# A change to a kernel

A Trainium2 kernel in raw Bass. Each change is traced through the code before it is run; then its result is given, and at the end why.

## The inputs

From the reference program:

~~~python
D_MODEL = 1024
BATCH = 1
SEQ = 1024
DEPTH = 2
DEC_BATCH = 8
DEC_SEQ = 4
PAST_LEN = 1024
PAGE_SIZE = 128
N_EVEN = (DEPTH + 1) // 2
N_ODD = DEPTH // 2
A_HEADS = 4
A_HEAD_DIM = D_MODEL // 8
A_WIDTH = A_HEADS * A_HEAD_DIM
A_CHUNK = 128
B_HEADS = 4
B_HEAD_DIM = D_MODEL // 8
B_WIDTH = B_HEADS * B_HEAD_DIM
B_CHUNK = 64
C_HEADS = 16
C_HEAD_DIM = D_MODEL // C_HEADS
C_WIDTH = C_HEADS * C_HEAD_DIM
C_QBLOCK = 128
C_BIAS_INIT = -7.0
FFN_HIDDEN = -(-8 * D_MODEL // (3 * 256)) * 256
DN_ALPHA = (2 * DEPTH) ** 0.25
DN_BETA = (8 * DEPTH) ** -0.25
LN_EPS = 1e-5
RMS_EPS = 1e-6
AB_SPLITS = [A_WIDTH, 2 * A_WIDTH, 2 * A_WIDTH + B_WIDTH, 2 * A_WIDTH + 2 * B_WIDTH, 2 * A_WIDTH + 3 * B_WIDTH]
AB_IN = 2 * A_WIDTH + 4 * B_WIDTH
kernel_name = 'hybrid_gmlp_hgrn2_stickbreak_step'
_drawn_inputs = setup_inputs
def setup_inputs(seed: int = 0) -> dict:
    key = jax.random.key(seed)
    ks = jax.random.split(key, 24)
    f32 = jnp.float32
    n = lambda i, shape: jax.random.normal(ks[i], shape, f32)
    n_pages = PAST_LEN // PAGE_SIZE
    n_pool = (DEC_BATCH * n_pages * 5) // 4
    page_table = jax.random.permutation(ks[5], n_pool)[:DEC_BATCH * n_pages].reshape(DEC_BATCH, n_pages).astype(jnp.int32)
    return {
        'x_prompt': n(0, (BATCH, SEQ, D_MODEL)),
        'x_sample': n(1, (DEC_BATCH, DEC_SEQ, D_MODEL)),
        'state_b': n(2, (N_EVEN, DEC_BATCH, B_HEADS, B_HEAD_DIM, B_HEAD_DIM)),
        'cache_k': n(3, (N_ODD, n_pool, PAGE_SIZE, C_HEADS, C_HEAD_DIM)),
        'cache_v': n(4, (N_ODD, n_pool, PAGE_SIZE, C_HEADS, C_HEAD_DIM)),
        'page_table': page_table,
        'ab_w_in': n(6, (N_EVEN, D_MODEL, AB_IN)) * D_MODEL ** -0.5,
        'ab_w_out': n(7, (N_EVEN, A_WIDTH + B_WIDTH, D_MODEL)) * ((A_WIDTH + B_WIDTH) ** -0.5 * DN_BETA),
        'a_w_s': n(8, (N_EVEN, A_HEADS, A_CHUNK, A_CHUNK)) * A_CHUNK ** -0.5,
        'a_b_s': 1.0 + 0.1 * n(9, (N_EVEN, A_HEADS, A_CHUNK)),
        'a_ln_g': 1.0 + 0.1 * n(10, (N_EVEN, A_WIDTH)),
        'a_ln_b': 0.1 * n(11, (N_EVEN, A_WIDTH)),
        'b_lb_logits': 0.5 * n(12, (DEPTH + 1, B_WIDTH)),
        'b_norm_g': 1.0 + 0.1 * n(13, (N_EVEN, B_HEAD_DIM)),
        'c_w_in': n(14, (N_ODD, D_MODEL, 3 * C_WIDTH)) * D_MODEL ** -0.5,
        'c_w_out': n(15, (N_ODD, C_WIDTH, D_MODEL)) * (C_WIDTH ** -0.5 * DN_BETA),
        'c_logit_bias': C_BIAS_INIT + 0.3 * n(23, (N_ODD, C_HEADS)),
        'ln1_g': 1.0 + 0.1 * n(16, (DEPTH, D_MODEL)),
        'ln1_b': 0.1 * n(17, (DEPTH, D_MODEL)),
        'ln2_g': 1.0 + 0.1 * n(18, (DEPTH, D_MODEL)),
        'ln2_b': 0.1 * n(19, (DEPTH, D_MODEL)),
        'ffn_w_gate': n(20, (DEPTH, D_MODEL, FFN_HIDDEN)) * D_MODEL ** -0.5,
        'ffn_w_up': n(21, (DEPTH, D_MODEL, FFN_HIDDEN)) * D_MODEL ** -0.5,
        'ffn_w_down': n(22, (DEPTH, FFN_HIDDEN, D_MODEL)) * (FFN_HIDDEN ** -0.5 * DN_BETA),
    }
def setup_inputs(seed=0):
    import zlib
    import numpy as np
    out = dict(_drawn_inputs(seed))
    spreads = {}
    factors = {'cache_k': 4.111, 'cache_v': 3.335, 'a_b_s': 2.845, 'b_norm_g': 3.702, 'c_logit_bias': 8.0}
    for name, (base, spread) in spreads.items():
        noise = np.random.default_rng([zlib.crc32(name.encode()), seed]).standard_normal(out[name].shape)
        drawn = base * np.exp(spread * noise) if base else spread * noise
        out[name] = jnp.asarray(drawn.astype(out[name].dtype))
    for name, factor in factors.items():
        out[name] = (out[name] * factor).astype(out[name].dtype)
    return out
~~~

## The kernel

This version passes the check below. Parts that the changes do not touch are left out, as marked.

~~~python
from contextlib import ExitStack
import concourse.bass as bass
from concourse import mybir
F32 = mybir.dt.float32
F32R = mybir.dt.float32r
I32 = mybir.dt.int32
ALU = mybir.AluOpType
ACT = mybir.ActivationFunctionType
AX = mybir.AxisListType.X
P = 128
D = 1024
KD = D // P
SEQ = 1024
DEC = 8
DQ = 4
NS = DEC * DQ
T = SEQ + NS
NP = SEQ // P
CW = T // 3
CH = [slice(c * CW, (c + 1) * CW) for c in range(3)]
HB = 4
FFN = 2816
NF = FFN // P
GROUPS = [(0, 8), (8, 8), (16, 6)]
PAGES = 8
NPAIR = 8
LEVELS = [64, 32, 16, 8, 4, 2, 1]
LAYERS = 2
ALPHA = 4.0 ** 0.25
LN_EPS = 1e-5
RMS_EPS = 1e-6
MASKED = -30000.0
ZCAP = 40.0
AB_TILES = 6 * HB
TB = {"ab": 0, "about": AB_TILES}
# ... lines 36 to 47 left out
N_TILES = _n
SLOT_LOADS = {}
# ... lines 50 to 52 left out
def hybrid_step(nc, x_prompt, x_sample, state_b, cache_k, cache_v, page_table, ab_w_in, ab_w_out, a_w_s, a_b_s,
# ... lines 54 to 57 left out
    with ctx:
        def sem(name):
            return ctx.enter_context(nc.semaphore(name))
        def place(stack, name, shape, dt=F32):
            return stack.enter_context(nc.sbuf_tensor(name, shape, dt))
        XH = place(ctx, "XH", [P, KD, T], F32R)
        XL = place(ctx, "XL", [P, KD, T], F32R)
        R = place(ctx, "R", [P, KD, T])
        RAW = [place(ctx, f"RAW{s}", [P, KD, P]) for s in range(2)]
        WH = [place(ctx, f"WH{s}", [P, KD, P], F32R) for s in range(2)]
        WL = [place(ctx, f"WL{s}", [P, KD, P], F32R) for s in range(2)]
# ... lines 69 to 80 left out
        with ExitStack() as s:
# ... lines 82 to 86 left out
            WT = place(s, "WT", [P, HB, P])
            WS = place(s, "WS", [NS, HB, NS])
# ... lines 89 to 92 left out
            U = place(s, "U", [P, T])
            V = place(s, "V", [P, T])
            VT = place(s, "VT", [P, NP + 1, P])
            Q = place(s, "Q", [P, T])
            K = place(s, "K", [P, T])
            G = place(s, "G", [P, T])
            EX = [place(s, f"EX{i}", [P, T]) for i in range(2)]
            VB = place(s, "VB", [P, NP + 1, P])
            SGG = place(s, "SGG", [P, T])
            SC = place(s, "SC", [P, NP + 1, P])
            KT = place(s, "KT", [P, NP + 1, P])
            SS = place(s, "SS", [P, NP, P])
            S0 = place(s, "S0", [P, DEC, P])
            DG = place(s, "DG", [P, 2, 8])
# ... lines 107 to 109 left out
        VX = V[0:NS, 0:DEC * P].rearrange("p (n v) -> p n v", n=DEC)
        XS = U[0:NS, 0:D]
        with ExitStack() as s:
            QH, QL, KH, KL = (place(s, n, [P, T], F32R) for n in ("QH", "QL", "KH", "KL"))
            KF = place(s, "KF", [P, T])
            VI = place(s, "VI", [P, T])
            KTOK = place(s, "KTOK", [P, NP + 1, P])
            VTOK = place(s, "VTOK", [P, NP + 1, P])
            Z = [place(s, f"Z{i}", [P, 512]) for i in range(4)]
            E = [place(s, f"E{i}", [P, 512]) for i in range(2)]
            SPH = [place(s, f"SPH{i}", [P, 512], F32R) for i in range(2)]
            SPL = [place(s, f"SPL{i}", [P, 512], F32R) for i in range(2)]
            KP = [place(s, f"KP{i}", [P, PAGES, P]) for i in range(2)]
            VP = [place(s, f"VP{i}", [P, PAGES, P]) for i in range(2)]
            KTP = [place(s, f"KTP{i}", [P, 512]) for i in range(2)]
            DZ = place(s, "DZ", [P, DEC, PAGES, 2, DQ])
            DE = place(s, "DE", [P, DEC, PAGES, 2, DQ])
            DSUF = place(s, "DSUF", [P, DEC, PAGES, 2 * DQ])
            QD = place(s, "QD", [P, DEC, 2, DQ])
            NZ = place(s, "NZ", [NS, DEC, 2, DQ])
            NE = place(s, "NE", [NS, DEC, 2, DQ])
# ... lines 131 to 134 left out
        with ExitStack() as s:
            HH = place(s, "HH", [P, KD, T], F32R)
            HL = place(s, "HL", [P, KD, T], F32R)
            SG = [place(s, f"SG{i}", [P, CW]) for i in range(3)]
            HF = [place(s, f"HF{i}", [P, CW]) for i in range(3)]
        with ExitStack() as s:
            SQ = [place(s, f"SQ{i}", [P, KD, CW]) for i in range(2)]
            LS = place(s, "LS", [P, T])
            RS = place(s, "RS", [P, T])
            YT = [place(s, f"YT{i}", [P, D]) for i in range(2)]
        banks = [ctx.enter_context(nc.psum_tensor(f"bank{i}", [P, 512], F32)) for i in range(8)]
        w_raw = [sem(f"w_raw{s}") for s in range(2)]
        w_split = sem("w_split")
        d_mm = sem("d_mm")
        d_ev = sem("d_ev")
# ... lines 150 to 173 left out
        lev_read = sem("lev_read")
        sc_zero = sem("sc_zero")
        vi_tr = sem("vi_tr")
        vb_ready = sem("vb_ready")
        vx_ready = sem("vx_ready")
        kt_tr = sem("kt_tr")
# ... lines 180 to 184 left out
        o_mm = sem("o_mm")
# ... lines 186 to 188 left out
        rms_std = sem("rms_std")
        o_own = sem("o_own")
        b_done = sem("b_done")
# ... lines 192 to 201 left out
        ab_out = sem("ab_out")
# ... lines 203 to 208 left out
        v_free = sem("v_free")
        kp_load = [sem(f"kp_load{i}") for i in range(2)]
        vp_load = [sem(f"vp_load{i}") for i in range(2)]
        kp_tr = sem("kp_tr")
# ... lines 213 to 218 left out
        kv_store = sem("kv_store")
# ... lines 220 to 227 left out
        narg = sem("narg")
# ... lines 229 to 237 left out
        dv_mm = sem("dv_mm")
        do_ev = sem("do_ev")
# ... lines 240 to 253 left out
        po_ev = sem("po_ev")
        m_hi = sem("m_hi")
        m_lo = sem("m_lo")
        res1 = sem("res1")
        res = sem("res")
        gate_read = sem("gate_read")
        up_read = sem("up_read")
        h_hi = sem("h_hi")
        h_lo = sem("h_lo")
# ... lines 263 to 295 left out
        STEPS = [(h, c, b) for h in range(2) for c in (1, 0) for b in range(4 * c + 3, -1, -1)]
        NST = len(STEPS)
        LOW = [max(b * P - 512 * c, 0) for _, c, b in STEPS]
        DIAG = [b >= 4 * c for _, c, b in STEPS]
        FIRST = [b == 4 * c + 3 for _, c, b in STEPS]
        FINAL = [b == 0 for _, c, b in STEPS]
        carries = lambda s: sum(not f for f in FINAL[:s + 1])
        NCARRY = carries(NST - 1)
# ... lines 304 to 306 left out
        N_POOL = cache_k.shape[1]
        ckp_v, cvp_v = (a[0, 0].rearrange("(n p) h d -> p n (h d)", p=P) for a in (ck_prompt, cv_prompt))
        cks_v, cvs_v = (a[0].rearrange("n t h d -> (n t) (h d)") for a in (ck_sample, cv_sample))
        GROUPS_AT = ((0, 1, 2), (3, 4, 5), (6, 7, 8), (9, 10, 11), (12, 13), (14, 15))
        LAST_LN = 2 * LAYERS - 1
        VBANK = (6, 7)
        VARB = (6, 7, 3)
        AB_COLS = (8, 12, 16, 20, 0, 4)
        PROWS, LROWS, BROW = EX[0][0:64, 0:P], EX[1][0:13, 0:P], Q[0:1, 0:1040]
# ... lines 316 to 325 left out
        XP = flat(R)[:, 0:NP * D].rearrange("p (n d) -> p n d", n=NP)
        @block.sync
        def _(sp):
# ... lines 329 to 343 left out
            def stream(stage, pairs, kb, k0, cols, first=0):
                with sp.Fori(first, pairs) as j:
                    for s in range(2):
                        w, col = cols(j, s)
                        col = sp.snap(col)
                        sp.wait_ge(w_split, 2 * TB[stage] + 4 * j + 2 * s)
                        sp.dma_start(RAW[s][:, 0:kb, :], w[:, bass.ds(col, 1), k0:k0 + kb]
                                     .rearrange("p n k c -> p (n k) c")).then_inc(w_raw[s], 16)
            def attention_loads():
                base = TB["c"]
                def tile(hp, j, nxt):
                    col = sp.snap(hp + nxt + NPAIR * j)
                    sp.wait_ge(w_split, 2 * base + 6 * (hp + nxt) + 2 * j + (2 if j == 0 else 0))
                    sp.dma_start(RAW[j % 2][:], w_c[:, bass.ds(col, 1)].rearrange("p n k c -> p (n k) c"))\
                      .then_inc(w_raw[j % 2], 16)
                def pages(hp, m, s, view, to, loaded, used, per):
                    _, ids = nc.values_load_multi_w_load_instructions(
                        pt[0:1, bass.ds(2 * PAGES * m + PAGES * s, PAGES)], engines=[mybir.EngineType.SP], min_val=0, max_val=N_POOL - 1)
                    first = sp.snap(hp * P)
                    sp.wait_ge(used, per * (DEC * hp + 2 * m + s) + 1)
                    for g in range(PAGES):
                        sp.dma_start(to[s][:, g, :], view[bass.ds(ids[g], 1), :, bass.ds(first, P)]
                                     .rearrange("o p c -> (o p) c")).then_inc(loaded[s], 16)
                def k_pages(hp, m, s):
                    pages(hp, m, s, ck_v, KP, kp_load, kp_tr, 2)
                def v_pages(hp, m, s):
                    pages(hp, m, s, cv_v, VP, vp_load, dv_mm, 1)
                def pair(hp, last):
                    tile(hp, 2, 0)
                    with sp.Fori(1, DEC // 2) as m:
                        for s in range(2):
                            k_pages(hp, m, s)
                    for s in range(2):
                        v_pages(hp, 0, s)
                    if last:
                        for j in range(2):
                            sp.wait_ge(w_split, 2 * TB["cout"] + 2 * j + (2 if j == 0 else 0))
                            sp.dma_start(RAW[j][:], w_co[:, j]).then_inc(w_raw[j], 16)
                    else:
                        for j in range(2):
                            tile(hp, j, 1)
                    for a, b, tok, ev in ((ckp_v, cks_v, KTOK, ktok_ev), (cvp_v, cvs_v, VTOK, vtok_ev)):
                        sp.wait_ge(pt_load, 16)
                        sp.wait_ge(ev, 3 * hp + 3)
                        sp.dma_start(a[:, :, bass.ds(2 * hp * (P // 2), P)], tok[:, 0:NP, :]).then_inc(kv_store, 16)
                        sp.dma_start(b[:, bass.ds(2 * hp * (P // 2), P)], tok[0:NS, NP, :]).then_inc(kv_store, 16)
                    with sp.Fori(1, DEC // 2) as m:
                        for s in range(2):
                            v_pages(hp, m, s)
                    if not last:
                        for s in range(2):
                            k_pages(hp + 1, 0, s)
                for j in range(2):
                    tile(0, j, 0)
                sp.wait_ge(at_pool, 3)
                sp.dma_start(pt[:], page_table.rearrange("(o n) g -> o (n g)", o=1)).then_inc(pt_load, 16)
                sp.wait_ge(pt_load, 16)
                for s in range(2):
                    k_pages(0, 0, s)
                with sp.Fori(0, NPAIR - 1) as hp:
                    pair(hp, False)
                pair(NPAIR - 1, True)
            with sp.Fori(0, HB) as h:
                for j, first in enumerate(AB_COLS):
                    col = sp.snap(h + first)
                    sp.wait_ge(w_split, 12 * h + 2 * j)
                    sp.dma_start(RAW[j % 2][:], w_ab[:, bass.ds(col, 1)].rearrange("p n k c -> p (n k) c"))\
                      .then_inc(w_raw[j % 2], 16)
            for l in range(LAYERS):
# ... lines 413 to 426 left out
            sp.wait_ge(y_out[1], 16 * (NP // 2))
            sp.wait_ge(ab_out, 48 * HB + 16)
        @block.gpsimd
        def _(pool):
# ... lines 431 to 446 left out
            for i, w in enumerate(LEVELS):
                late = levmask[:, i, :].rearrange("p (n a r) -> p n a r", a=2, r=w)[:, :, 1, :]
                nc.gpsimd.memset(late, 1.0).then_inc(set_pool, 1)
            pool.wait_ge(set_pool, 17)
            for i, w in enumerate(LEVELS):
                late = levmask[:, i, :].rearrange("p (n a r) -> p n a r", a=2, r=w)[:, :, 1, :]
                nb = P // (2 * w)
                nc.gpsimd.affine_select(out=late, in_=late, compare_op=ALU.is_ge, fill=0.0, base=0,
                                        pattern=[[-2 * w, nb], [0, w]], channel_multiplier=1).then_inc(set_pool, 1)
                pool.wait_ge(set_pool, 18 + 2 * i)
                nc.gpsimd.affine_select(out=late, in_=late, compare_op=ALU.is_ge, fill=0.0, base=w - 1,
                                        pattern=[[2 * w, nb], [0, w]], channel_multiplier=-1).then_inc(set_pool, 1)
            pool.wait_ge(par_ev, 5)
            nc.gpsimd.affine_select(out=WT[:], in_=WT[:], compare_op=ALU.is_ge, fill=0.0, base=0,
                                    pattern=[[0, HB], [1, P]], channel_multiplier=-1).then_inc(wt_done, 1)
            def split(slot, kb, loads, before, used):
                pool.wait_ge(w_raw[slot], 16 * loads)
                pool.wait_ge(d_mm, 3 * used)
                nc.gpsimd.tensor_tensor(WH[slot][:, 0:kb, :], RAW[slot][:, 0:kb, :],
                                        zero[:].to_broadcast([P, kb, P]), ALU.add).then_inc(w_split, 1)
                pool.wait_ge(w_split, before + 3)
                nc.gpsimd.tensor_tensor(WL[slot][:, 0:kb, :], RAW[slot][:, 0:kb, :],
                                        WH[slot][:, 0:kb, :].bitcast(F32), ALU.subtract).then_inc(w_split, 1)
            def splits(stage, pairs, kb, first=0):
                n = TB[stage]
                l0, l1 = SLOT_LOADS[stage]
                with pool.Fori(first, pairs) as j:
                    split(0, kb, l0 + j + 1, 2 * n + 4 * j, n + 2 * j)
                    split(1, kb, l1 + j + 1, 2 * n + 4 * j + 2, n + 2 * j + 1)
# ... lines 476 to 478 left out
            def attention_pool():
                pool.wait_ge(ln_norm, 6)
                nc.gpsimd.memset(cap[:], 1e30).then_inc(at_pool, 1)
                nc.gpsimd.memset(capnew[:], 1e30).then_inc(at_pool, 1)
                nc.gpsimd.memset(QD[:], 0.0).then_inc(at_pool, 1)
                pool.wait_ge(at_pool, 3)
                nc.gpsimd.affine_select(out=cap[:], in_=cap[:], compare_op=ALU.is_ge, fill=MASKED, base=-1,
                                        pattern=[[1, P]], channel_multiplier=-1).then_inc(at_pool, 1)
# ... lines 487 to 512 left out
            def norm_rest(n):
                for c in range(3):
                    pool.wait_ge(x_hi, 3 * n + c + 1)
                    nc.gpsimd.tensor_tensor(XL[:, :, CH[c]], R[:, :, CH[c]], XH[:, :, CH[c]].bitcast(F32),
                                            ALU.subtract).then_inc(x_lo, 1)
# ... lines 518 to 530 left out
        def _(act):
# ... lines 532 to 537 left out
            act.wait_ge(lb_max, 4)
            nc.scalar.activation(lbw[:, 4:16], lbw[:, 4:16], ACT.Exp).then_inc(lb_exp, 1)
            def copy_out(c, n, to):
                act.wait_ge(d_mm, n + c + 4)
                nc.scalar.activation(to[:, CH[c]], banks[c][:, 0:CW], ACT.Copy).then_inc(d_ev, 1)
            def level_exp(h, i):
                w = LEVELS[i] if i < 7 else P
                act.wait_ge(diff_ready, 8 * h + i + 1)
                e = EX[i % 2][:, 0:SEQ if 2 < w < P else T]
                nc.scalar.activation(e, e, ACT.Exp).then_inc(exp_ready, 1)
            with act.Fori(0, HB) as h:
                n = 18 * h
                act.wait_ge(b_done, h + 1)
                act.wait_ge(ab_out, 48 * h + 16)
                act.dma_start(S0[:], s0_v[:, bass.ds(h, 1)].rearrange("k h n v -> k (h n) v")).then_inc(s0_load, 16)
                for c in range(3):
                    copy_out(c, n, Q)
                act.wait_ge(d_ev, n + 6)
                nc.scalar.activation(Q[:], Q[:], ACT.Silu).then_inc(q_act, 1)
                for c in range(3):
                    copy_out(c, n + 3, EX[1])
                act.wait_ge(d_ev, n + 9)
                nc.scalar.activation(K[:], EX[1][:], ACT.Sigmoid, scale=-1.0).then_inc(sig_ready, 1)
                nc.scalar.activation(G[:], EX[1][:], ACT.Sigmoid).then_inc(sig_ready, 1)
# ... lines 562 to 594 left out
                for c in range(3):
                    nc.scalar.activation(Q[:, CH[c]], banks[3 + c][:, 0:CW], ACT.Sqrt, bias=epsrms[:],
                                         scale=1.0 / P).then_inc(rms_std, 1)
                act.wait_ge(sst_own, 3 * h + 3)
                act.dma_start(s0o_v[:, bass.ds(h, 1)].rearrange("k h n v -> k (h n) v"), S0[:]).then_inc(ab_out, 16)
            act.wait_ge(b_done, HB + 1)
            act.wait_ge(a_done, HB)
            act.wait_ge(ab_out, 48 * HB + 16)
            for k in range(KD):
                nc.scalar.activation(HH[:, k, :], R[:, k, :], ACT.Copy).then_inc(m_hi, 1)
            def attention_act():
                act.wait_ge(at_pool, 8)
                nc.scalar.preload_act_table_set("natural_log_exp_and_others")
                with act.Fori(0, NPAIR) as hp:
                    n = 3 * (TB["c"] + 3 * hp)
                    nc.scalar.activation(pbias[:], cbias[:, bass.ds(2 * hp, 2)], ACT.Copy).then_inc(pb_ready, 1)
                    for c in range(3):
                        act.wait_ge(d_mm, n + c + 4)
                        if c == 2:
                            for h in range(2):
                                r = slice(64 * h, 64 * h + 64)
                                nc.scalar.activation(QD[r, :, h, :], banks[2][r, CW - NS:CW].rearrange("p (n i) -> p n i", i=DQ),
                                                     ACT.Copy, scale=0.125)
                        nc.scalar.activation(QH[:, CH[c]], banks[c][:, 0:CW], ACT.Copy, scale=0.125).then_inc(q_hi, 1)
                    for c in range(3):
                        act.wait_ge(d_mm, n + 3 + c + 4)
                        nc.scalar.activation(KF[:, CH[c]], banks[c][:, 0:CW], ACT.Copy)
                        nc.scalar.activation(KH[:, CH[c]], banks[c][:, 0:CW], ACT.Copy).then_inc(k_hi, 1)
                    for c in range(3):
                        act.wait_ge(d_mm, n + 6 + c + 4)
                        nc.scalar.activation(VI[:, CH[c]], banks[c][:, 0:CW], ACT.Copy).then_inc(v_free, 1)
                    act.wait_ge(kv_store, 64 * hp + 16)
                    for b in range(2):
                        act.wait_ge(vtok_tr, 3 * hp + b + 1)
# ... lines 629 to 642 left out
                    def logits(s):
                        if s >= 4:
                            act.wait_ge(pv_mm, NST * hp + s - 3)
                        act.wait_ge(z_mm, NST * hp + s + 1)
                        c, h = slice(LOW[s], 512), STEPS[s][0]
                        nc.scalar.activation(Z[s % 4][:, c], banks[6 + s % 2][:, c], ACT.Identity,
                                             bias=pbias[:, h:h + 1]).then_inc(zc, 1)
                    def log1p_exp(s):
                        e = E[s % 2][:, LOW[s]:512]
                        act.wait_ge(e_min, NST * hp + s + 1)
                        nc.scalar.activation(e, e, ACT.Exp).then_inc(e_exp, 1)
                        act.wait_ge(e_exp, NST * hp + s + 1)
                        nc.scalar.activation(e, e, ACT.Ln, bias=1.0).then_inc(e_ln, 1)
                    def weights(s):
                        z = Z[s % 4][:, LOW[s]:512]
                        act.wait_ge(arg_ready, NST * hp + s + 1)
                        nc.scalar.activation(z, z, ACT.Exp).then_inc(w_ready, 1)
                    def output(s):
                        h, c, _ = STEPS[s]
                        r = slice(64 * h, 64 * h + 64)
                        act.wait_ge(pv_mm, NST * hp + s + 1)
                        nc.scalar.activation(R[r, bass.ds(hp, 1), 512 * c:512 * c + 512].rearrange("p k t -> p (k t)"),
                                             banks[4][r, :], ACT.Copy).then_inc(po_ev, 1)
# ... lines 666 to 715 left out
            for l in range(LAYERS):
# ... lines 717 to 719 left out
                for g, (_, kg) in enumerate(GROUPS):
                    done = ffn_pairs[l, g]
                    if g:
                        act.wait_ge(d_mm, 3 * (TB["down", l, g - 1] + KD) + 3)
                    with act.Fori(0, kg) as j:
                        for c in range(3):
                            act.wait_ge(d_mm, 3 * TB["up", l, g] + 6 * j + c + 4)
                            act.wait_ge(up_read, 3 * done + 3 * j + c + 1)
                            nc.scalar.activation(SG[c][:], banks[c][:, 0:CW], ACT.Silu).then_inc(gate_read, 1)
                        for c in range(3):
                            act.wait_ge(up_read, 3 * done + 3 * j + c + 4)
                            nc.scalar.activation(HH[:, bass.ds(j, 1), CH[c]].rearrange("p k t -> p (k t)"),
                                                 HF[c][:], ACT.Copy).then_inc(h_hi, 1)
                norm_act(2 * l + 1)
        @block.vector
        def _(dve):
# ... lines 736 to 741 left out
            dve.wait_ge(set_dve, 5)
            v.memset(resets[:, 0:SEQ:P], 0.0).then_inc(set_dve, 1)
            v.memset(resets[:, SEQ:T:DQ], 0.0).then_inc(set_dve, 1)
            for i, (s, n) in enumerate(((w_split, 2), (d_mm, 3), (d_ev, 3), (res1, 3), (up_read, 3), (h_lo, 3), (lev_read, 1), (kp_tr, 3), (dv_mm, 2), (b_done, 1), (kt_tr, 1), (vi_tr, 1), (o_mm, 1), (rms_std, 1), (narg, 1), (po_ev, 1), (do_ev, 1), (ab_out, 16), (kv_store, 16), (v_free, 3))):
                v.memset(credit[:, i:i + 1], 0.0).then_inc(s, n)
            dve.wait_ge(set_pool, 31)
            v.tensor_copy(triR[:], tri[:]).then_inc(set_dve, 1)
# ... lines 749 to 784 left out
            def halves(a, w, n):
                return a[:, 0:n].rearrange("p (n a w) -> p n a w", a=2, w=w)
            def diff(h, i):
                w = LEVELS[i]
                n = SEQ if w > 2 else T
                if i == 0:
                    dve.wait_ge(kt_tr, 3 * h + 1)
                    dve.wait_ge(g_ready, h + 1)
                if i >= 2:
                    dve.wait_ge(lev_mm, 8 * h + i - 1)
                g, e = halves(G, w, n), halves(EX[i % 2], w, n)
                mid = g[:, :, 0, w - 1:w].to_broadcast([P, n // (2 * w), w])
                v.tensor_tensor(e[:, :, 0, :], mid, g[:, :, 0, :], ALU.subtract)
                v.tensor_tensor(e[:, :, 1, :], g[:, :, 1, :], mid, ALU.subtract).then_inc(diff_ready, 1)
            def decayed(h, i):
                w = LEVELS[i]
                n = SEQ if w > 2 else T
                e, q, k = halves(EX[i % 2], w, n), halves(Q, w, n), halves(K, w, n)
                dve.wait_ge(exp_ready, 11 * h + i + 1)
                v.tensor_tensor(e[:, :, 0, :], e[:, :, 0, :], k[:, :, 0, :], ALU.mult)
                v.tensor_tensor(e[:, :, 1, :], e[:, :, 1, :], q[:, :, 1, :], ALU.mult).then_inc(x_ready, 1)
            def take(h, i):
                dve.wait_ge(lev_mm, 8 * h + i + 1)
                dve.wait_ge(lev_read, 8 * h + i + 1)
                v.memset(pad[:, i:i + 1], 0.0)
                mask = (levmask[:, i, :] if i < 7 else ident[:]).bitcast(I32)
                for b in range(2):
                    last = v.copy_predicated(SC[:, 4 * b:4 * b + 4, :], mask[:, None, :].to_broadcast([P, 4, P]),
                                             banks[6 + b][:].rearrange("p (n t) -> p n t", n=4))
                if i >= 5:
                    last = v.copy_predicated(SC[0:NS, NP, 0:NS], mask[0:NS, 0:NS], banks[5][0:NS, 0:NS])
                last.then_inc(lev_read, 1)
            def turned(h, waited, to, ready):
                for b in range(2):
                    dve.wait_ge(waited, 3 * h + b + 1 + 1)
                    v.tensor_copy(to[:, 4 * b:4 * b + 4, :].rearrange("p n c -> p (n c)"), banks[3 + b][:]).then_inc(ready, 1)
                dve.wait_ge(waited, 3 * h + 3 + 1)
                v.tensor_copy(to[0:NS, NP, :], banks[5][0:NS, P:2 * P]).then_inc(ready, 1)
# ... lines 823 to 920 left out
                    def pages_copied(gs):
                        for g in gs:
                            dve.wait_ge(kp_tr, 16 * hp + g + 3 + 1)
                            if g >= 2:
                                dve.wait_ge(kp_z, 16 * hp + g - 1)
                            v.tensor_copy(KTP[g % 2][:], banks[3 + g % 2][:]).then_inc(kp_ev, 1)
# ... lines 927 to 974 left out
                    def softplus_in(s):
                        c = slice(LOW[s], 512)
                        z, e = Z[s % 4], E[s % 2]
                        dve.wait_ge(zc, NST * hp + s + 1)
                        if DIAG[s]:
                            d = z[:, LOW[s]:LOW[s] + P]
                            v.tensor_tensor(d, d, cap[:], ALU.min).then_inc(capped, 1)
                            dve.wait_ge(capped, sum(DIAG) * hp + sum(DIAG[:s + 1]))
                        if s >= 2:
                            dve.wait_ge(spl_ready, NST * hp + s - 1)
                        v.tensor_scalar(e[:, c], z[:, c], ZCAP, None, ALU.min).then_inc(e_min, 1)
                    def softplus_out(s):
                        c = slice(LOW[s], 512)
                        dve.wait_ge(e_ln, NST * hp + s + 1)
                        v.tensor_tensor(E[s % 2][:, c], E[s % 2][:, c], Z[s % 4][:, c], ALU.max).then_inc(sp_ready, 1)
                        dve.wait_ge(sp_ready, NST * hp + s + 1)
                        if s >= 2:
                            if FINAL[s - 2]:
                                dve.wait_ge(tri_mm, NST * hp + s - 1)
                            else:
                                dve.wait_ge(carry_mm, NCARRY * hp + carries(s - 2))
                        v.tensor_copy(SPH[s % 2][:, c], E[s % 2][:, c]).then_inc(sph_ready, 1)
                    def exponent(s):
                        z = Z[s % 4][:, LOW[s]:512]
                        dve.wait_ge(tri_mm, NST * hp + s + 1)
                        v.tensor_tensor(z, z, banks[3][:, LOW[s]:512], ALU.subtract).then_inc(arg_ready, 1)
# ... lines 1001 to 1011 left out
            def residual(stage, g):
                with dve.Fori(0, KD // 2) as j:
                    for s in range(2):
                        for c in range(3):
                            u = 6 * j + 3 * s + c
                            r, xh, xl = (a[:, bass.ds(2 * j + s, 1), CH[c]].rearrange("p k t -> p (k t)") for a in (R, XH, XL))
                            dve.wait_ge(d_mm, 3 * TB[stage] + u + 4)
                            if g:
                                v.tensor_tensor(r, r, banks[c][:, 0:CW], ALU.add).then_inc(res1, 1)
                                continue
                            v.scalar_tensor_tensor(out=r, in0=xh.bitcast(F32), scalar=ALPHA, in1=banks[c][:, 0:CW],
                                                   op0=ALU.mult, op1=ALU.add).then_inc(res1, 1)
                            dve.wait_ge(res1, units[stage] + u + 4)
                            v.scalar_tensor_tensor(out=r, in0=xl.bitcast(F32), scalar=ALPHA, in1=r,
                                                   op0=ALU.mult, op1=ALU.add).then_inc(res, 1)
            def bcast(a, c):
                return a[:, None, CH[c]].to_broadcast([P, KD, CW])
            def norm_dve(n):
                dve.wait_ge(res1, ln_units[n][0] + 3)
                dve.wait_ge(res, ln_units[n][1])
                for c in range(3):
# ... lines 1033 to 1045 left out
            for l in range(LAYERS):
# ... lines 1047 to 1050 left out
                for g, (_, kg) in enumerate(GROUPS):
                    done = ffn_pairs[l, g]
                    with dve.Fori(0, kg) as j:
                        for c in range(3):
                            dve.wait_ge(gate_read, 3 * done + 3 * j + c + 1)
                            dve.wait_ge(d_mm, 3 * TB["up", l, g] + 6 * j + 3 + c + 4)
                            dve.wait_ge(h_lo, 3 * done + 3 * j + c + 1)
                            v.tensor_tensor(HF[c][:], SG[c][:], banks[c][:, 0:CW], ALU.mult).then_inc(up_read, 1)
                        for c in range(3):
                            hh, hl = (a[:, bass.ds(j, 1), CH[c]].rearrange("p k t -> p (k t)") for a in (HH, HL))
                            dve.wait_ge(h_hi, 3 * done + 3 * j + c + 1)
                            v.tensor_tensor(hl, HF[c][:], hh.bitcast(F32), ALU.subtract).then_inc(h_lo, 1)
                    residual(("down", l, g), g)
                norm_dve(2 * l + 1)
# ... lines 1065 to 1072 left out
        def _(pe):
# ... lines 1074 to 1099 left out
            def product(slot, kb, c, xh, xl):
                n = 0
                for k in range(kb):
                    for w, x in ((WH, xh), (WL, xh), (WH, xl)):
                        last = t.matmul(banks[c][:, 0:CW], w[slot][:, k, :], x[:, k, CH[c]],
                                        start=n == 0, stop=n == 3 * kb - 1)
                        n += 1
                return last.then_inc(d_mm, 1)
            def scores(h, i):
                if i < 7:
                    pe.wait_ge(x_ready, 9 * h + i + 1)
                pe.wait_ge(lev_read, 8 * h + i + 1)
                left, right = (K, Q) if i == 7 else (EX[i % 2], EX[i % 2])
                for n in range(NP):
                    c = slice(n * P, (n + 1) * P)
                    last = t.matmul(banks[6 + n // 4][:, (n % 4) * P:(n % 4) * P + P], left[:, c], right[:, c], start=True, stop=True)
                if i >= 5:
                    last = t.matmul(banks[5][0:NS, 0:NS], left[:, SEQ:T], right[:, SEQ:T], start=True, stop=True)
                last.then_inc(lev_mm, 1)
            def turn(src, b0, b2, o2, done):
                for n in range(NP):
                    last = t.transpose(banks[b0 + n // 4][:, (n % 4) * P:(n % 4) * P + P], src[:, n * P:(n + 1) * P], ident[:])
                    if n % 4 == 3:
                        last.then_inc(done, 1)
                t.transpose(banks[b2][0:NS, o2:o2 + P], src[:, SEQ:T], ident[:]).then_inc(done, 1)
            with pe.Fori(0, HB) as h:
                n = 18 * h
                for j in range(6):
                    for c in range(3):
                        if c == 0:
                            pe.wait_ge(w_split, 12 * h + 2 * j + 4)
                        pe.wait_ge(d_ev, n + 3 * j + c + 1)
                        product(j % 2, KD, c, XH, XL)
                        if 9 <= 3 * j + c < 17:
                            scores(h, 3 * j + c - 9)
                    if j == 2:
                        pe.wait_ge(d_ev, n + 12)
                        pe.wait_ge(rms_std, 3 * h + 1)
                        turn(U, 3, 5, P, vi_tr)
                pe.wait_ge(x_ready, 9 * h + 9)
                pe.wait_ge(vb_ready, 3 * h + 3)
                pe.wait_ge(lev_read, 8 * h + 9)
                turn(EX[0], 3, 5, P, kt_tr)
                pe.wait_ge(kt_ready, 3 * h + 3)
# ... lines 1144 to 1180 left out
            def attention_pe():
# ... lines 1182 to 1186 left out
                with pe.Fori(0, NPAIR) as hp:
                    n = n0 + 3 * hp
                    def turn_pages(g):
                        if g % 2 == 0:
                            pe.wait_ge(kp_load[g // 2 % 2], 16 * PAGES * (4 * hp + g // 4 + 1))
                        if g >= 2:
                            pe.wait_ge(kp_ev, 16 * hp + g - 1)
                        for i in range(4):
                            last = t.transpose(banks[3 + g % 2][:, i * P:(i + 1) * P], KP[g // 2 % 2][:, 4 * (g % 2) + i, :], ident[:])
                        last.then_inc(kp_tr, 1)
                    def page_logits(g):
                        pe.wait_ge(kp_ev, 16 * hp + g + 1)
                        if g == 0:
                            pe.wait_ge(q_hi, 3 * hp + 3)
                            pe.wait_ge(do_ev, 2 * hp + 1)
                        for i in range(4):
                            o = 64 * (g // 2) + 8 * (4 * (g % 2) + i)
                            last = t.matmul(banks[5][:, o:o + 8], KTP[g % 2][:, i * P:(i + 1) * P],
                                            QD[:, g // 2].rearrange("p h i -> p (h i)"), start=True, stop=True)
                        last.then_inc(kp_z, 1)
                    for j in range(3):
                        for c in range(3):
                            if c == 0:
                                pe.wait_ge(w_split, 2 * n + 2 * j + 4)
                            if j == 0:
                                pe.wait_ge(x_lo, 3 + c + 1)
                                pe.wait_ge(v_free, 3 * hp + c + 1)
                                if c == 0:
                                    pe.wait_ge(narg, hp + 1)
                            else:
                                pe.wait_ge(qk_free, 6 * hp + 3 * (j - 1) + c + 1)
                            product(j % 2, KD, c, XH, XL)
                            if j:
                                if j == 1 and c == 0:
                                    pe.wait_ge(po_ev, 4 * hp + 1)
                                for g in GROUPS_AT[3 * (j - 1) + c]:
                                    turn_pages(g)
                                    if g:
                                        page_logits(g - 1)
                    page_logits(15)
                    pe.wait_ge(v_free, 3 * hp + 6)
                    for src, bs, done in ((KF, (0, 1, 2), ktok_tr), (VI, (6, 7, 3), vtok_tr)):
                        for m in range(NP):
# ... lines 1230 to 1234 left out
                    def logits(s):
                        h, c, b = STEPS[s]
                        r, lo = slice(64 * h, 64 * h + 64), LOW[s]
                        if s < 2:
                            pe.wait_ge(vtok_ev, 3 * hp + 3)
                            pe.wait_ge(qk_free, 6 * hp + 6)
                        else:
                            pe.wait_ge(zc, NST * hp + s - 1)
                        for i, (k, q) in enumerate(((KH, QH), (KL, QH), (KH, QL))):
                            last = t.matmul(banks[6 + s % 2][:, lo:512], k[r, b * P:(b + 1) * P], q[r, 512 * c + lo:512 * c + 512],
                                            start=i == 0, stop=i == 2)
                        last.then_inc(z_mm, 1)
                    def sums(s, m, first, done):
                        lo = LOW[s]
                        t.matmul(banks[3][:, lo:512], m[:], SPH[s % 2][:, lo:512], start=first, stop=False, skip_group_check=True)
                        t.matmul(banks[3][:, lo:512], m[:], SPL[s % 2][:, lo:512], start=False, stop=True,
                                 skip_group_check=True).then_inc(done, 1)
                    def values(s):
                        h, c, b = STEPS[s]
                        r, lo = slice(64 * h, 64 * h + 64), LOW[s]
                        pe.wait_ge(w_ready, NST * hp + s + 1)
                        if FIRST[s]:
                            pe.wait_ge(po_ev, 4 * hp + chunks_done(s) + 1)
                            pe.wait_ge(nz_ready, 2 * hp + 2)
                        t.matmul(banks[4][r, lo:512], VTOK[:, b, r], Z[s % 4][:, lo:512], start=FIRST[s], stop=FINAL[s],
                                 skip_group_check=True).then_inc(pv_mm, 1)
                    def sample_values(m):
                        if m == 0:
                            pe.wait_ge(dw_ready, hp + 1)
                            pe.wait_ge(nw_ready, hp + 1)
                        pe.wait_ge(vp_load[m % 2], 16 * PAGES * (4 * hp + m // 2 + 1))
                        to = banks[5][:, 8 * m:8 * m + 8]
                        for g in range(PAGES):
                            t.matmul(to, VP[m % 2][:, g, :], DE[:, m, g].rearrange("p h i -> p (h i)"), start=g == 0, stop=False)
                        t.matmul(to, VTOK[0:NS, NP, :], NE[:, m].rearrange("p h i -> p (h i)"), start=False, stop=True).then_inc(dv_mm, 1)
# ... lines 1270 to 1296 left out
            def out_stage(stage, kb):
                with pe.Fori(0, KD // 2) as j:
                    for s in range(2):
                        for c in range(3):
                            if c == 0:
                                pe.wait_ge(w_split, 2 * TB[stage] + 4 * j + 2 * s + 4)
                            pe.wait_ge(res1, units[stage] + 6 * j + 3 * s + c + 1)
                            product(s, kb, c, HH, HL)
            def norm_pe(n):
                for c in range(3):
                    pe.wait_ge(ln_sum, 3 * n + c + 1)
                    t.matmul(banks[3 + c][:, 0:CW], ones[:], LS[:, CH[c]], start=True, stop=True).then_inc(ln_mean, 1)
                for c in range(3):
                    pe.wait_ge(ln_sum2, 3 * n + c + 1)
                    if c == 2:
                        pe.wait_ge(ln_cent, 3 * n + 1)
                    t.matmul(banks[VARB[c]][:, 0:CW], ones[:], LS[:, CH[c]], start=True, stop=True).then_inc(ln_var, 1)
            pe.wait_ge(m_lo, KD)
            for l in range(LAYERS):
# ... lines 1316 to 1319 left out
                for g, (_, kg) in enumerate(GROUPS):
                    stage, done = ("up", l, g), ffn_pairs[l, g]
                    if g:
                        pe.wait_ge(res1, units["down", l, g - 1] + 3 * KD + 3)
                    with pe.Fori(0, kg) as j:
                        for s in range(2):
                            for c in range(3):
                                if c == 0:
                                    pe.wait_ge(w_split, 2 * TB[stage] + 4 * j + 2 * s + 4)
                                if s == 0:
                                    pe.wait_ge(x_lo, 6 * l + c + 1)
                                    pe.wait_ge(up_read, 3 * done + 3 * j + c + 1)
                                else:
                                    pe.wait_ge(gate_read, 3 * done + 3 * j + c + 1)
                                product(s, KD, c, XH, XL)
                    pe.wait_ge(h_lo, 3 * (done + kg) + 3)
                    out_stage(("down", l, g), kg)
                norm_pe(2 * l + 1)
# ... lines 1338 to 1348 left out
_INS = ["x_prompt", "x_sample", "state_b", "cache_k", "cache_v", "page_table", "ab_w_in", "ab_w_out", "a_w_s",
        "a_b_s", "a_ln_g", "a_ln_b", "b_lb_logits", "b_norm_g", "c_w_in", "c_w_out", "c_logit_bias", "ln1_g",
        "ln1_b", "ln2_g", "ln2_b", "ffn_w_gate", "ffn_w_up", "ffn_w_down"]
_OUTS = [(1, SEQ, D), (DEC, DQ, D), (1, DEC, DQ, 512), (1, 1, HB, P, P), (1, DEC, HB, P, P),
         (1, 1, SEQ, 16, 64), (1, 1, SEQ, 16, 64), (1, DEC, DQ, 16, 64), (1, DEC, DQ, 16, 64)]
def kernel(**inputs):
# ... lines 1355 to 1360 left out
    for name in _INS:
        a = _np.ascontiguousarray(inputs[name])
        arrays[f"in_{name}_dram"] = a
        args.append(nc.dram_tensor(f"in_{name}_dram", a.shape, _mybir.dt.from_np(a.dtype), kind="ExternalInput").ap())
    for i, shape in enumerate(_OUTS):
        args.append(nc.dram_tensor(f"out_{i}_dram", shape, _mybir.dt.float32, kind="ExternalOutput").ap())
# ... lines 1367 to 1370 left out
~~~

## The check

Each version is built for the chip and then run in the instruction-level simulator with its race detector on. The run must end, and the outputs must be finite and agree with the reference within bounds. A version can fail by a data race, a semaphore race, a deadlock, NaN or inf, wrong values, a read of memory that it has not written, or a refusal by the build. The simulator fills memory that was never written with NaN and refuses most reads of bytes that still belong to an earlier tile. The race detector takes semaphore waits and drains, with what follows from them, as order. Queue order serves between TensorE's matmuls and transposes, except in the row-tile case below; on another engine it does not order a compute instruction's write after an earlier compute instruction's read, whatever the distance. It also counts as data races, when nothing orders them, two engines on one PSUM bank and 32-partition quadrant, reads included; two matmuls from different row tiles of one tiling mode into one bank and quadrant; and two Pool instructions in which different Q7 cores both read or both write the same 16 partitions, the cores being counted from each operand's start partition. A wait on an engine's compute instruction covers its earlier compute instructions. Most reads of SBUF or PSUM bytes last written under another tensor's name are refused, padding included.

## Change 1, to the kernel above

~~~diff
--- before.py
+++ after.py
@@ -346,14 +346,14 @@
                     for s in range(2):
                         w, col = cols(j, s)
                         col = sp.snap(col)
-                        sp.wait_ge(w_split, 2 * TB[stage] + 4 * j + 2 * s)
+                        sp.wait_ge(w_split, 2 * TB[stage] + 4 * j + 2 * s + 1)
                         sp.dma_start(RAW[s][:, 0:kb, :], w[:, bass.ds(col, 1), k0:k0 + kb]
                                      .rearrange("p n k c -> p (n k) c")).then_inc(w_raw[s], 16)
             def attention_loads():
                 base = TB["c"]
                 def tile(hp, j, nxt):
                     col = sp.snap(hp + nxt + NPAIR * j)
-                    sp.wait_ge(w_split, 2 * base + 6 * (hp + nxt) + 2 * j + (2 if j == 0 else 0))
+                    sp.wait_ge(w_split, 2 * base + 6 * (hp + nxt + 1) + 2 * j + (2 if j == 0 else 0))
                     sp.dma_start(RAW[j % 2][:], w_c[:, bass.ds(col, 1)].rearrange("p n k c -> p (n k) c"))\
                       .then_inc(w_raw[j % 2], 16)
                 def pages(hp, m, s, view, to, loaded, used, per):
@@ -377,7 +377,7 @@
                         v_pages(hp, 0, s)
                     if last:
                         for j in range(2):
-                            sp.wait_ge(w_split, 2 * TB["cout"] + 2 * j + (2 if j == 0 else 0))
+                            sp.wait_ge(w_split, 2 * TB["cout"] + 2 * j + (2 if j == 0 else 0) + 1)
                             sp.dma_start(RAW[j][:], w_co[:, j]).then_inc(w_raw[j], 16)
                     else:
                         for j in range(2):
@@ -406,7 +406,7 @@
             with sp.Fori(0, HB) as h:
                 for j, first in enumerate(AB_COLS):
                     col = sp.snap(h + first)
-                    sp.wait_ge(w_split, 12 * h + 2 * j)
+                    sp.wait_ge(w_split, 12 * h + 2 * j + 1)
                     sp.dma_start(RAW[j % 2][:], w_ab[:, bass.ds(col, 1)].rearrange("p n k c -> p (n k) c"))\
                       .then_inc(w_raw[j % 2], 16)
             for l in range(LAYERS):
@@ -461,10 +461,10 @@
                                     pattern=[[0, HB], [1, P]], channel_multiplier=-1).then_inc(wt_done, 1)
             def split(slot, kb, loads, before, used):
                 pool.wait_ge(w_raw[slot], 16 * loads)
-                pool.wait_ge(d_mm, 3 * used)
+                pool.wait_ge(d_mm, 3 * used + 1)
                 nc.gpsimd.tensor_tensor(WH[slot][:, 0:kb, :], RAW[slot][:, 0:kb, :],
                                         zero[:].to_broadcast([P, kb, P]), ALU.add).then_inc(w_split, 1)
-                pool.wait_ge(w_split, before + 3)
+                pool.wait_ge(w_split, before + 3 + 1)
                 nc.gpsimd.tensor_tensor(WL[slot][:, 0:kb, :], RAW[slot][:, 0:kb, :],
                                         WH[slot][:, 0:kb, :].bitcast(F32), ALU.subtract).then_inc(w_split, 1)
             def splits(stage, pairs, kb, first=0):
@@ -538,7 +538,7 @@
             act.wait_ge(lb_max, 4)
             nc.scalar.activation(lbw[:, 4:16], lbw[:, 4:16], ACT.Exp).then_inc(lb_exp, 1)
             def copy_out(c, n, to):
-                act.wait_ge(d_mm, n + c + 4)
+                act.wait_ge(d_mm, n + c + 4 + 1)
                 nc.scalar.activation(to[:, CH[c]], banks[c][:, 0:CW], ACT.Copy).then_inc(d_ev, 1)
             def level_exp(h, i):
                 w = LEVELS[i] if i < 7 else P
@@ -609,7 +609,7 @@
                     n = 3 * (TB["c"] + 3 * hp)
                     nc.scalar.activation(pbias[:], cbias[:, bass.ds(2 * hp, 2)], ACT.Copy).then_inc(pb_ready, 1)
                     for c in range(3):
-                        act.wait_ge(d_mm, n + c + 4)
+                        act.wait_ge(d_mm, n + c + 4 + 1)
                         if c == 2:
                             for h in range(2):
                                 r = slice(64 * h, 64 * h + 64)
@@ -617,11 +617,11 @@
                                                      ACT.Copy, scale=0.125)
                         nc.scalar.activation(QH[:, CH[c]], banks[c][:, 0:CW], ACT.Copy, scale=0.125).then_inc(q_hi, 1)
                     for c in range(3):
-                        act.wait_ge(d_mm, n + 3 + c + 4)
+                        act.wait_ge(d_mm, n + 3 + c + 4 + 1)
                         nc.scalar.activation(KF[:, CH[c]], banks[c][:, 0:CW], ACT.Copy)
                         nc.scalar.activation(KH[:, CH[c]], banks[c][:, 0:CW], ACT.Copy).then_inc(k_hi, 1)
                     for c in range(3):
-                        act.wait_ge(d_mm, n + 6 + c + 4)
+                        act.wait_ge(d_mm, n + 6 + c + 4 + 1)
                         nc.scalar.activation(VI[:, CH[c]], banks[c][:, 0:CW], ACT.Copy).then_inc(v_free, 1)
                     act.wait_ge(kv_store, 64 * hp + 16)
                     for b in range(2):
@@ -720,10 +720,10 @@
                 for g, (_, kg) in enumerate(GROUPS):
                     done = ffn_pairs[l, g]
                     if g:
-                        act.wait_ge(d_mm, 3 * (TB["down", l, g - 1] + KD) + 3)
+                        act.wait_ge(d_mm, 3 * (TB["down", l, g - 1] + KD + 1) + 3)
                     with act.Fori(0, kg) as j:
                         for c in range(3):
-                            act.wait_ge(d_mm, 3 * TB["up", l, g] + 6 * j + c + 4)
+                            act.wait_ge(d_mm, 3 * TB["up", l, g] + 6 * j + c + 4 + 1)
                             act.wait_ge(up_read, 3 * done + 3 * j + c + 1)
                             nc.scalar.activation(SG[c][:], banks[c][:, 0:CW], ACT.Silu).then_inc(gate_read, 1)
                         for c in range(3):
@@ -742,7 +742,7 @@
             dve.wait_ge(set_dve, 5)
             v.memset(resets[:, 0:SEQ:P], 0.0).then_inc(set_dve, 1)
             v.memset(resets[:, SEQ:T:DQ], 0.0).then_inc(set_dve, 1)
-            for i, (s, n) in enumerate(((w_split, 2), (d_mm, 3), (d_ev, 3), (res1, 3), (up_read, 3), (h_lo, 3), (lev_read, 1), (kp_tr, 3), (dv_mm, 2), (b_done, 1), (kt_tr, 1), (vi_tr, 1), (o_mm, 1), (rms_std, 1), (narg, 1), (po_ev, 1), (do_ev, 1), (ab_out, 16), (kv_store, 16), (v_free, 3))):
+            for i, (s, n) in enumerate(((w_split, 3), (d_mm, 4), (d_ev, 3), (res1, 3), (up_read, 3), (h_lo, 3), (lev_read, 1), (kp_tr, 3), (dv_mm, 2), (b_done, 1), (kt_tr, 1), (vi_tr, 1), (o_mm, 1), (rms_std, 1), (narg, 1), (po_ev, 1), (do_ev, 1), (ab_out, 16), (kv_store, 16), (v_free, 3))):
                 v.memset(credit[:, i:i + 1], 0.0).then_inc(s, n)
             dve.wait_ge(set_pool, 31)
             v.tensor_copy(triR[:], tri[:]).then_inc(set_dve, 1)
@@ -1015,7 +1015,7 @@
                         for c in range(3):
                             u = 6 * j + 3 * s + c
                             r, xh, xl = (a[:, bass.ds(2 * j + s, 1), CH[c]].rearrange("p k t -> p (k t)") for a in (R, XH, XL))
-                            dve.wait_ge(d_mm, 3 * TB[stage] + u + 4)
+                            dve.wait_ge(d_mm, 3 * TB[stage] + u + 4 + 1)
                             if g:
                                 v.tensor_tensor(r, r, banks[c][:, 0:CW], ALU.add).then_inc(res1, 1)
                                 continue
@@ -1053,7 +1053,7 @@
                     with dve.Fori(0, kg) as j:
                         for c in range(3):
                             dve.wait_ge(gate_read, 3 * done + 3 * j + c + 1)
-                            dve.wait_ge(d_mm, 3 * TB["up", l, g] + 6 * j + 3 + c + 4)
+                            dve.wait_ge(d_mm, 3 * TB["up", l, g] + 6 * j + 3 + c + 4 + 1)
                             dve.wait_ge(h_lo, 3 * done + 3 * j + c + 1)
                             v.tensor_tensor(HF[c][:], SG[c][:], banks[c][:, 0:CW], ALU.mult).then_inc(up_read, 1)
                         for c in range(3):
@@ -1127,7 +1127,7 @@
                 for j in range(6):
                     for c in range(3):
                         if c == 0:
-                            pe.wait_ge(w_split, 12 * h + 2 * j + 4)
+                            pe.wait_ge(w_split, 12 * h + 2 * j + 4 + 1)
                         pe.wait_ge(d_ev, n + 3 * j + c + 1)
                         product(j % 2, KD, c, XH, XL)
                         if 9 <= 3 * j + c < 17:
@@ -1207,7 +1207,7 @@
                     for j in range(3):
                         for c in range(3):
                             if c == 0:
-                                pe.wait_ge(w_split, 2 * n + 2 * j + 4)
+                                pe.wait_ge(w_split, 2 * n + 2 * j + 4 + 1)
                             if j == 0:
                                 pe.wait_ge(x_lo, 3 + c + 1)
                                 pe.wait_ge(v_free, 3 * hp + c + 1)
@@ -1299,7 +1299,7 @@
                     for s in range(2):
                         for c in range(3):
                             if c == 0:
-                                pe.wait_ge(w_split, 2 * TB[stage] + 4 * j + 2 * s + 4)
+                                pe.wait_ge(w_split, 2 * TB[stage] + 4 * j + 2 * s + 4 + 1)
                             pe.wait_ge(res1, units[stage] + 6 * j + 3 * s + c + 1)
                             product(s, kb, c, HH, HL)
             def norm_pe(n):
@@ -1325,7 +1325,7 @@
                         for s in range(2):
                             for c in range(3):
                                 if c == 0:
-                                    pe.wait_ge(w_split, 2 * TB[stage] + 4 * j + 2 * s + 4)
+                                    pe.wait_ge(w_split, 2 * TB[stage] + 4 * j + 2 * s + 4 + 1)
                                 if s == 0:
                                     pe.wait_ge(x_lo, 6 * l + c + 1)
                                     pe.wait_ge(up_read, 3 * done + 3 * j + c + 1)
~~~

### Trace

1. The hunks in diff order.
- `stream`: SP wait on `w_split` before a `RAW[s]` load, +1.
- `tile` in `attention_loads`: `6 * (hp + nxt)` becomes `6 * (hp + nxt + 1)`, on `w_split`, before `RAW[j % 2]`.
- last pair's `w_co` loads: `w_split` wait +1.
- AB loop loads: `w_split` wait +1.
- `split`: `d_mm` wait +1, `w_split` wait +1 (WH, WL, RAW).
- `copy_out`: `d_mm` +1 (banks 0-2).
- `attention_act`: three `d_mm` waits +1.
- FFN on ACT: group wait gets `KD + 1` inside the factor of 3; the Silu wait +1.
- credits on DVE: `(w_split, 2)` to `(w_split, 3)`, `(d_mm, 3)` to `(d_mm, 4)`.
- `residual` and HF: `d_mm` +1.
- PE: four `w_split` waits +1 (AB, attention, `out_stage`, up).
No shape, bank, buffer or operand changes.

2. The credits. `v.memset(credit[:, i:i + 1], 0.0).then_inc(s, n)` adds a start value once per semaphore. Real progress needed by a wait is its threshold minus the credit: 3 for `w_split`, 4 for `d_mm` now. A wait that grew by exactly 1 keeps its meaning. Two hunks do not read as +1: `tile` and the FFN group wait. All others are checked for arithmetic first.

3. AB loads. Tile i = 6h + j waits for `12 * h + 2 * j + 1` = 2i + 1.
- i=0: 1, met by credit 3. i=1: 3, met by credit 3.
- i=2: 5, so 2 real increments, both halves of tile 0, which was the earlier user of RAW[0].
- i=13 (h=2, j=1): 27, so 24 real, tiles 0 to 11; tile 11 used RAW[1].
- i=23: 47, so 44 real, tiles 0 to 21.
The old form gave the same real counts. The slot is free when it is reloaded.

4. `split`. For tile 0 in `ab`, `d_mm` 3*0+1 = 1 is met by credit 4. For tile 2 it is 7, so 3 real products: tile 0's three chunks, the readers of WH[0] and WL[0]. `pool.wait_ge(w_split, before + 3 + 1)` with `before` = 2i asks 2i + 1 real, the WH write of tile i itself, before WL reads it. GpSimd's own write and read are thus ordered by a semaphore, which the Trainium skill asks for across Q7 cores. It holds.

5. PE and readers. AB: `12 * h + 2 * j + 4 + 1` less 3 is 2i + 2, so both halves of tile i. `2 * TB[stage] + 4 * j + 2 * s + 4 + 1` has the same form. `copy_out` with n=0, c=0: 5 less 4 is 1 product; c=2: 3 products. `residual`, u=0: 3*TB + 5 - 4 = 3*TB + 1. HF at j=0, c=0: 3*TB + 3 + 5 - 4 = 3*TB + 4, the fourth product. All of these match the old meaning.

6. The FFN group wait: does the +3 stop ACT? For g=1 the new value is 3*(X + KD + 1) + 3 with X = TB["down", l, 0]; less 4 it is 3*(X + KD) + 2. The old one asked 3*(X + KD). So ACT now also wants two products of the next tile, which is the first gate tile of group 1 if TB numbers stages in issue order (its filling lines are left out; the down and up waits on one running count bear it out). Can PE issue those two before ACT goes on? PE needs `res1` at `units["down", l, g - 1] + 3 * KD + 3`, which DVE's `residual` supplies from `d_mm` alone; then `up_read` at 3*done + c + 1, where credit 3 covers c=0 to 2 once the earlier pairs are done; and `x_lo`, long met. The tile's weights need only SP, Pool and old `d_mm` counts. PE therefore makes three gate products without ACT, and the wait is met. HH is still not rewritten before the down products read it. The wait is stricter and harmless.

7. `tile`, the other odd one. Each attention tile has global index i = base + 3*(hp + nxt) + j. The old threshold was 2i, plus 2 for j=0, because j=0 follows j=2 in slot 0. A credit raised by 1 calls for 2i + 1, plus 2 for j=0. The new one is `2 * base + 6 * (hp + nxt + 1) + 2 * j + (2 if j == 0 else 0)` = 2i + 6, plus 2 for j=0. Less credit 3, real increments needed: 2i + 5 for j=0, 2i + 3 for j=1 and j=2.

8. First trip by hand: `for j in range(2): tile(0, j, 0)` opens `attention_loads`. j=0: i = base, threshold 2*base + 8, real need 2*base + 5. Tiles 0 to base-1 can give at most 2*base. With AB 24, about 8, and layer 0's FFN (16+8)+(16+8)+(12+8) = 68, base comes to 100, so the wait is 208 and the semaphore tops out at 203; the shortage of 5 holds for any base that counts the earlier tiles.

9. Can another increment supply the five? `w_split` is raised by the two GpSimd instructions in `split`, two per tile, and by the one credit. The next five would come from tiles base, base+1 and base+2. Each `split` begins with `pool.wait_ge(w_raw[slot], 16 * loads)`, and the load of tile base is the `dma_start` right behind the blocked wait on the same SP program. SP cannot pass it, so `w_raw[0]` does not rise and Pool cannot split. The pool's attention calls are partly left out, but a split without its load would contradict that printed wait.

10. Who else is caught: PE at `pe.wait_ge(w_split, 2 * n + 2 * j + 4 + 1)` waits for tile base's split, so `d_mm` stops; ACT's `attention_act` waits on `d_mm` for n + c + 5. The page table load also sits behind SP's wait. Middle and last trips (hp=3, or nxt=1 at hp=6) would want the same excess but are not reached. The last `w_co` loads read +1 and would be sound.

11. Does anything fail earlier? The printed waits of layer 0 keep their real counts, so no new race or bad read appears there. `d_mm` or `w_split` waits in left-out lines cannot be judged.

12. Weighing. The FFN group wait is stricter but satisfiable. The `tile` wait asks SP for splits of tiles that SP has yet to load, a cycle between SP and Pool on every schedule at the start of attention. The forecast is a deadlock in layer 1, after layer 0 finishes.

Verdict before the run: it deadlocks (chance of passing: 2 in 100).

### Result

The version deadlocked.

~~~text
DeadlockException: Deadlock detected!
simulate(): machine quiescent with 7 timeline(s) still parked — deadlock:
  Core 0: PL waits for SP, SP waits for PL.
  The program has branches, so an instruction said to be still to come may never run.
  Core 0: PL is stuck at I-3300 (EventSemaphore, just before kernel.py:465): w_raw0 (Sem100) is 800 and must be >= 816. SP I-340 (DMACopy, kernel.py:357) would add 16, but SP is stuck at it; 11 more instructions would add to it.
  Core 0: SP is stuck at I-340 (DMACopy, kernel.py:357): w_split (Sem102) is 203 and must be >= 208. PL I-3301 (TensorTensor, kernel.py:465) would add 1, but comes 1 instruction after I-3300, where PL is stuck; 37 more instructions would add to it.
  Core 0: DVE is stuck at I-6153 (TensorScalarPtr, kernel.py:929): q_hi (Sem161) is 0 and must be >= 1. ACT I-4390 (Activation, kernel.py:618) would add 1, but ACT is stuck at it; 2 more instructions would add to it.
  Core 0: PE is stuck at I-9509 (EventSemaphore, just before kernel.py:1104): w_split (Sem102) is 203 and must be >= 205. PL I-3301 (TensorTensor, kernel.py:465) would add 1, but comes 1 instruction after I-3300, where PL is stuck; 37 more instructions would add to it.
  Core 0: ACT is stuck at I-4390 (Activation, kernel.py:618): d_mm (Sem103) is 304 and must be >= 305. PE I-9539 (Matmult, kernel.py:1104) would add 1, but comes 26 instructions after I-9509, where PE is stuck; 50 more instructions would add to it.
~~~

## Trying a fix

Steps 7 to 9 found it: SP I-340, the load in `tile`, wants `w_split` 208 against 203, while PL waits for that load, `w_raw0` 800 of 816. The 1 went inside the factor of 6. The FFN group wait has the slip inside its factor of 3.

~~~diff
--- before.py
+++ after.py
@@ -354,5 +354,5 @@
                 def tile(hp, j, nxt):
                     col = sp.snap(hp + nxt + NPAIR * j)
-                    sp.wait_ge(w_split, 2 * base + 6 * (hp + nxt + 1) + 2 * j + (2 if j == 0 else 0))
+                    sp.wait_ge(w_split, 2 * base + 6 * (hp + nxt) + 2 * j + (2 if j == 0 else 0) + 1)
                     sp.dma_start(RAW[j % 2][:], w_c[:, bass.ds(col, 1)].rearrange("p n k c -> p (n k) c"))\
                       .then_inc(w_raw[j % 2], 16)
@@ -721,5 +721,5 @@
                     done = ffn_pairs[l, g]
                     if g:
-                        act.wait_ge(d_mm, 3 * (TB["down", l, g - 1] + KD + 1) + 3)
+                        act.wait_ge(d_mm, 3 * (TB["down", l, g - 1] + KD) + 3 + 1)
                     with act.Fori(0, kg) as j:
                         for c in range(3):
~~~

At hp 0 both opening tiles now ask 203, which `w_split` has reached. Less credit 3, every tile's wait keeps the real count of the passing kernel, and the FFN group wait, less credit 4, asks its old 3 * (X + KD). No buffer or order changes. The risk left is a `w_split` or `d_mm` wait in a left-out line that did not follow the raised credit, which layer 1 would show first; since the diff touches none, that is unlikely. Chance of passing: 94 in 100.

The patched version passed the check.

The run confirms that both opening tiles pass with 203 and that no wait in left-out lines breaks under the raised credits in the simulator; the patched version was not run on a chip. The patch cures the fault and gives up nothing: both credits stay raised. The FFN hunk restores the real count 3*(X + KD), but it was not tested alone, and layer 0 had already finished without it. No printed wait remains to mend.

## Why change 1 failed

The rule comes from the code: a wait may ask only for increments that do not depend on the waiting instruction. Before the change, credit 2 and the term `6 * (hp + nxt)` made the first threshold 202, which the 200 earlier split increments and the credit meet exactly. A chip would most likely hang as well (not run), since the Trainium skill page on debugging hangs lists unsatisfiable semaphore waits as a cause.

The trace in hindsight. The forecast was right and reached the real cause. Steps 7 to 9 decided it, and the message confirms their threshold and their shortage of 5.

Step 11 is false where it says "The printed waits of layer 0 keep their real counts". The FFN group wait on ACT runs in layer 0 as well, and in the failing version its real count rises from 3*(X + KD) to 3*(X + KD) + 2, as step 6 itself works out.

Step 8 took 8 tiles for the stage `about`, and step 6 assumed that TB numbers stages in issue order. Both leaned on left-out lines. The message fits them: `w_split` at 203 and `d_mm` at 304 (4 + 300) agree with base 100. Layer 0 ran through with the stricter FFN wait, which bears out step 6 in calling it harmless there.

To carry over. When a semaphore's starting credit is raised, a wait keeps its real count if its threshold grows by the same amount. A wait that grows by more, as when the 1 falls inside a multiplied bracket, asks for more real increments. That is harmless only if those increments can come without anything behind the wait, so compute the first trip's threshold against them.
